# A change to a kernel

A Trainium2 kernel in raw Bass. Each change is traced through the code before it is run; then its result is given, and at the end why.

## The inputs

From the reference program:

~~~python
D_MODEL = 1024
BATCH = 1
SEQ = 512
DEPTH = 1
N_MEM = 256
D_MIX = D_MODEL
D_HYENA = D_MIX // 2
HYENA_GROUPS = 8
HYENA_ORDER = 2
D_MLSTM = D_MIX - D_HYENA
MLSTM_HEADS = 4
MLSTM_HEAD_DIM = D_MLSTM // MLSTM_HEADS
MLSTM_CHUNK = 64
FILTER_BANDS = 16
FILTER_EMB = 1 + 2 * FILTER_BANDS
FILTER_HIDDEN = 64
FILTER_DIRS = 2
FILTER_CH = HYENA_ORDER * FILTER_DIRS * D_HYENA
FILTER_OUT_SCALE = 0.05
DECAY_TARGET = 1e-2
SHORT_DECAY_PCT = 0.3
LONG_DECAY_PCT = 1.5
XATTN_HEADS = 4
XATTN_HEAD_DIM = D_MODEL // XATTN_HEADS
D_FF = 4 * D_MODEL
EPS = 1e-6
HY_COLS = (HYENA_ORDER + 1) * D_HYENA
ML_QK_COLS = 2 * D_MLSTM
ML_GATE_COLS = 4 * MLSTM_HEADS
D_IN_PROJ = HY_COLS + ML_QK_COLS + 2 * D_MLSTM + ML_GATE_COLS
CHUNK = 64
CONV_WIDTH = D_MODEL
CONV_GROUPS = 16
CONV_K = 3
LRU_WIDTH = D_MODEL
LRU_HEADS = 16
LRU_HEAD_DIM = LRU_WIDTH // LRU_HEADS
LRU_CONV_K = 4
LRU_C = 8.0
D_FF_2 = ((-(-8 * D_MODEL // 3)) + 255) // 256 * 256
RMS_EPS = 1e-6
def setup_inputs(seed=0):
    out = dict(first_inputs(seed))
    for name, value in second_inputs(seed + 1).items():
        if name != "x":
            out[name + "_2"] = value
    return out
def setup_inputs(seed=0):
    import zlib
    import numpy as np
    out = dict(_drawn_inputs(seed))
    spreads = {}
    factors = {'hy_filt_freq1': 8.0,
     'hy_filt_freq2': 8.0,
     'hy_norm_g': 4.124,
     'ml_conv_b': 4.245,
     'ml_norm_g': 3.862,
     'norm_x_g': 8.0,
     'norm_mem_g': 8.0,
     'norm_ff_g': 2.793,
     'lru_ba_2': 24.096,
     'lru_bx_2': 8.0,
     'gate_bias_2': 8.0,
     'ln2_g_2': 4.804}
    for name, (base, spread) in spreads.items():
        noise = np.random.default_rng([zlib.crc32(name.encode()), seed]).standard_normal(out[name].shape)
        drawn = base * np.exp(spread * noise) if base else spread * noise
        out[name] = jnp.asarray(drawn.astype(out[name].dtype))
    for name, factor in factors.items():
        out[name] = (out[name] * factor).astype(out[name].dtype)
    return out
~~~

## The kernel

This version passes the check below. Parts that the changes do not touch are left out, as marked.

~~~python
import math
from contextlib import ExitStack
import numpy as np
import concourse.bass as bass
from concourse import mybir
F32 = mybir.dt.float32
F32R = mybir.dt.float32r
ALU = mybir.AluOpType
ACT = mybir.ActivationFunctionType
AX = mybir.AxisListType
# ... lines 11 to 23 stand in the diff
S_VO = S_SPEC + N_SPEC
S_QK = S_VO + N_VO
S_GATE = S_QK + N_QK
S_Z = S_GATE + N_GATE
S_HY = S_Z + N_Z
S_WOUT = S_HY + 2 * N_HY
# ... lines 30 to 36 left out
N_STRIPS = S_FFN + N_FFN
E_SPEC = N_KV
E_VO = E_SPEC + N_SPEC
E_QK = E_VO + N_VO
E_GATE = E_QK + N_QK
E_Z = E_GATE + N_GATE
E_HY = E_Z + N_Z
E_WOUT = E_HY + 8
E_WQ = E_WOUT + N_SQ
E_XO = E_WQ + N_SQ
E_FF = E_XO + N_SQ
E_IN = E_FF + N_FF
# ... lines 49 to 55 stand in the diff
BLOCKS_FIRST = 3 * KT
FFN_CHUNKS = (8, 8, 6)
COLUMNS = (("mix_g", 8), ("tc0", 12), ("tc1", 12), ("tc2", 12), ("tcb", 12), ("qc0", 8), ("qc1", 8), ("qc2", 8),
           ("qcb", 8), ("gate_b", 4), ("x_g", 8), ("mem_g", 8), ("ff_g", 8), ("fin_g", 8), ("ln1_g", 8),
           ("ca0", 8), ("ca1", 8), ("ca2", 8), ("cb0", 8), ("cb1", 8), ("cb2", 8), ("cb3", 8), ("cbb", 8),
           ("ba", 8), ("bx", 8), ("lam", 8), ("gba", 8), ("gbb", 8), ("ln2_g", 8), ("fin2_g", 8),
           ("hy_g", 4), ("ml_g", 4), ("fb1", 1), ("fr1", 1), ("fb2", 1), ("fr2", 1), ("not0", 4))
# ... lines 63 to 69 left out
KB = 1024
# ... lines 71 to 75 left out
class Chain:
    def __init__(self, eng, sem):
        self.eng, self.sem, self.n, self.off = eng, sem, 0, 0
    def add(self, ins):
        ins.then_inc(self.sem, 1)
        self.n += 1
    def sync(self):
        self.eng.wait_ge(self.sem, self.off + self.n)
# ... lines 84 to 101 left out
def build(nc, A, out):
    ctx = ExitStack()
    with ctx:
        def at(name, cols, offset, dt=F32):
            return nc.alloc_sbuf_tensor_at("m_" + name, [P, cols], dt, offset=SBUF0 + offset)
        def sem(name):
            return ctx.enter_context(nc.semaphore(name))
        raw = at("raw", RING * STRIP, 0)
        w_lo = at("w_lo", RING * STRIP, 0, F32R)
        w_hi = at("w_hi", RING * STRIP, 16 * KB, F32R)
        h = at("h", KT * T, 96 * KB)
        XH = at("XH", KT * T, 64 * KB, F32R)
        XL = at("XL", KT * T, 80 * KB, F32R)
# ... lines 115 to 131 left out
        cbuf = at("cbuf", 2 * T, 188 * KB + 128)
        czA = at("czA", T, 46 * KB)
        pbuf = at("pbuf", T + 2, 192 * KB + 5632)
        W = at("W", 2 * 10 * P, 32 * KB)
        gM = at("gM", 2 * T, 42 * KB)
        gF = at("gF", 2 * T, 32 * KB)
        gA = at("gA", 2 * T, 36 * KB)
        gE = at("gE", 2 * T, 108 * KB)
        gX = at("gX", 2 * T, 112 * KB)
        gY = at("gY", 2 * T, 116 * KB)
# ... lines 142 to 149 stand in the diff
        mem_sq = at("mem_sq", KT * MEM, 64 * KB)
        NH = at("NH", KT * MEM, 160 * KB, F32R)
        NL = at("NL", KT * MEM, 168 * KB, F32R)
        K = at("K", KT * MEM, 48 * KB)
        V = at("V", 2 * D, 56 * KB)
        Q = at("Q", KT * T, 136 * KB)
        PR = at("PR", 2 * TT * MEM, 112 * KB)
        PT = at("PT", 2 * T, 120 * KB)
# ... lines 158 to 177 left out
        s0 = at("s0", T, small + 9760)
        s1 = at("s1", T, small + 11808)
        acc = at("acc", T, small + 13856)
        misc = at("misc", 80, small + 15904)
        def col(name, k=0, rows=P):
            return const[0:rows, COL[name] + k:COL[name] + k + 1]
        def dcol(name, k):
            return const[:, bass.ds(k + COL[name], 1)]
        ps = ctx.enter_context(nc.psum_tensor("ps", [P, 8, T], F32))
        def tile(buf, k):
            return buf[:, k * T:(k + 1) * T]
# ... lines 189 to 193 left out
        def f(ap):
            return ap.bitcast(F32)
        landed = [sem(f"landed{i}") for i in range(RING)]
        hi_ready = sem("hi_ready")
        lo_ready = sem("lo_ready")
        pe_done = sem("pe_done")
# ... lines 200 to 207 left out
        dchain = sem("dchain")
# ... lines 209 to 228 left out
        z_conv = sem("z_conv")
# ... lines 230 to 243 left out
        m_out = sem("m_out")
        m_outused = sem("m_outused")
        n_inv = sem("n_inv")
        n_root = sem("n_root")
        y_ready = sem("y_ready")
# ... lines 249 to 254 stand in the diff
        mem_sqr = sem("mem_sqr")
        mem_col = sem("mem_col")
        s_done = sem("s_done")
        s_max = sem("s_max")
        s_exp = sem("s_exp")
# ... lines 260 to 282 left out
        def causal(n):
            d, j = n // TT % 2, n % TT
            return slice(0, (j + 1) * P) if d else slice(j * P, T)
        def weights(n, tt=None):
            d, j, r = n // TT % 2, n % TT, causal(n)
            at0 = P * (10 + j * (j + 1) // 2) if d else P * (TT * j - j * (j - 1) // 2)
            if tt is None:
                return W[:, at0:at0 + r.stop - r.start]
# ... lines 291 to 293 left out
        def _(sp):
# ... lines 295 to 298 left out
            full, rest = divmod(N_STRIPS - RING, RING)
            with sp.Fori(0, full) as i:
                for u in range(RING):
                    sp.wait_ge(pe_done, i * RING + u + 1)
# ... lines 303 to 305 left out
            for u in range(rest):
                n = RING + full * RING + u
                sp.wait_ge(pe_done, n - RING + 1)
# ... lines 309 to 314 left out
        def _(pool):
            def low(slot):
                c = slice(slot * STRIP, (slot + 1) * STRIP)
                nc.gpsimd.tensor_tensor(w_lo[:, c], raw[:, c], f(w_hi[:, c]), ALU.subtract).then_inc(lo_ready, 1)
            full, rest = divmod(N_STRIPS, RING)
            with pool.Fori(0, full) as i:
                for u in range(RING):
                    pool.wait_ge(hi_ready, i * RING + u + 1)
                    low(u)
            for u in range(rest):
                pool.wait_ge(hi_ready, full * RING + u + 1)
                low(u)
        @block.tensor
        def _(pe):
            def three(dst, slot, k, xh, xl, first, last):
                c = slice(slot * STRIP + k * P, slot * STRIP + (k + 1) * P)
                pe.matmul(dst, w_hi[:, c], xh, start=first, stop=False)
                pe.matmul(dst, w_hi[:, c], xl, start=False, stop=False)
                return pe.matmul(dst, w_lo[:, c], xh, start=False, stop=last)
            def strip(n, slot, bank, xh, xl, kt=KT, taken=None, needs=None, counts=None, width=T):
# ... lines 335 to 339 left out
                for k in range(kt):
                    if counts is not None:
                        pe.wait_ge(counts[0], counts[1] + (k + 1))
                    mm = three(ps[:, bank, 0:width], slot, k, xh[:, k * width:(k + 1) * width],
                               xl[:, k * width:(k + 1) * width], k == 0, k == kt - 1)
                mm.then_inc(pe_done, 1)
# ... lines 346 to 355 left out
            for n in range(N_KV):
# ... lines 357 to 359 left out
                elif n % 2:
# ... lines 361 to 365 left out
                    for mt in range(2):
                        for k in range(KT):
# ... lines 368 to 371 left out
                            mm = pe.matmul(dst, NL[:, a], both[0][:, :, k, :], start=False, stop=(k == KT - 1))
                    mm.then_inc(pe_done, 2)
                if n == 0:
                    pe.wait_ge(mem_sqr, 1)
                    for k in range(KT):
                        mm = pe.matmul(ps[:, 7, 0:MEM], ones, mem_sq[:, k * MEM:(k + 1) * MEM],
                                       start=(k == 0), stop=(k == KT - 1))
                    mm.then_inc(norm_all, 1)
# ... lines 380 to 382 left out
                if n == 3:
                    pe.wait_ge(norm_rstd, 1)
                    for mt in range(2):
                        mm = pe.matmul(ps[:, 6, mt:mt + 1], rstd[0:1, mt * P:(mt + 1) * P], ones[0:1, 0:1],
                                       start=True, stop=True)
                    mm.then_inc(mem_col, 1)
                if n in TAPS_AFTER:
# ... lines 390 to 396 left out
                    for g in range(4):
                        mm = pe.matmul(ps[:, 4 + g, :], hid[0:64, tt * P:(tt + 1) * P],
                                       w3[0:64, g * T:(g + 1) * T], start=True, stop=True)
                    mm.then_inc(f_tap, 1)
            pe.wait_ge(evac, E_SPEC)
            pe.wait_ge(f_pair, 2 * TT)
            for s in range(N_SPEC):
# ... lines 404 to 407 left out
                for part in range(2 if s < 4 else 1):
                    for o in range(2):
                        for k in range(TT):
                            mm = three(ps[:, (s % 2) * 4 + part * 2 + o, :], n % RING, part * TT + k,
                                       tap(part, 0, o * TT + k), tap(part, 1, o * TT + k), k == 0, k == TT - 1)
                mm.then_inc(pe_done, 1)
# ... lines 414 to 416 left out
            def transposed(bank, b):
                for tt in range(TT):
                    mm = pe.transpose(ps[:, bank, tt * P:(tt + 1) * P], cbuf[:, b * T + tt * P:b * T + (tt + 1) * P],
# ... lines 420 to 433 left out
            def z_turn(m):
                pe.wait_ge(z_conv, m + 1)
                if m:
                    pe.wait_ge(z_kept, m)
                else:
                    pe.wait_ge(vo_kept, N_VO)
                transposed(4, 0).then_inc(z_turned, 1)
            def blocks(first, end):
                for b in range(first, end):
# ... lines 443 to 449 left out
                    mm = three(ps[:, 2 + m % 2, :], n % RING, k, tile(XH, k), tile(XL, k), k == 0, k == KT - 1)
                    if k == KT - 1:
                        mm.then_inc(pe_done, 1)
            blocks(0, BLOCKS_FIRST)
            pe.wait_ge(g_rows, 1)
            for q, src in enumerate((gA, gE)):
                if q:
                    pe.wait_ge(g_em, 1)
                for d in range(2):
                    for tt in range(TT):
                        c = q * 32 + (d * TT + tt) * 4
                        mm = pe.transpose(ps[:, 7, c:c + 4], src[0:4, d * T + tt * P:d * T + (tt + 1) * P],
                                          ident[0:4, 0:4])
            mm.then_inc(g_cols, 1)
            pe.wait_ge(qk_free, N_QK + 2)
# ... lines 465 to 471 left out
            def outputs(unit):
# ... lines 473 to 478 left out
                for tt in range(TT):
                    js = range(tt, TT) if d else range(tt + 1)
                    for j in js:
                        v = (hd * TT + j) * (P + 1)
                        mm = pe.matmul(ps[:, 6 + tt // 2, (tt % 2) * 256:(tt % 2) * 256 + P + 1],
                                       weights(unit * TT + j, tt), VX[:, v:v + P + 1],
                                       start=(j == js[0]), stop=(j == js[-1]))
                mm.then_inc(m_out, 1)
# ... lines 487 to 499 left out
            z_turn(N_Z - 1)
            outputs(7)
            def back(first, tiles, count0):
                for q in range(4):
                    b = 6 + q % 2
                    if q >= 2:
                        pe.wait_ge(mixed, count0 + q - 1)
                    for tt in range(TT):
                        c = (first + q) * T + tt * P
# ... lines 509 to 543 stand in the diff
            pe.wait_ge(ld_h, 16)
            square(S_WOUT, E_WOUT, XH, XL, N_SQ)
            norm(2)
            square(S_WQ, E_WQ, YH, YL, N_SQ, (x_ready, KT))
            def scores(hd):
                if hd >= 2:
                    pe.wait_ge(s_exp, TT * (hd - 1))
                for tt in range(TT):
                    for dt in range(2):
                        c = 2 * hd + dt
                        mm = pe.matmul(ps[:, (hd % 2) * 6 + tt // 2, (tt % 2) * MEM:(tt % 2 + 1) * MEM],
                                       Q[:, c * T + tt * P:c * T + (tt + 1) * P], K[:, c * MEM:(c + 1) * MEM],
                                       start=(dt == 0), stop=(dt == 1))
                    mm.then_inc(s_done, 1)
            pe.wait_ge(evac, E_XO)
            scores(0)
            for hd in range(4):
# ... lines 561 to 565 left out
                for mt in range(2):
                    for tt in range(TT):
                        c = (hd % 2) * TT * MEM + tt * MEM + mt * P
                        mm = pe.transpose(ps[:, 2 + mt, tt * P:(tt + 1) * P], PR[:, c:c + P], ident)
                mm.then_inc(s_t, 1)
# ... lines 571 to 573 left out
                for dt in range(2):
                    for mt in range(2):
                        c = mt * D + (2 * hd + dt) * P
                        mm = pe.matmul(ps[:, 4 + dt, :], V[:, c:c + P], PT[:, mt * T:(mt + 1) * T],
                                       start=(mt == 0), stop=(mt == 1))
                    mm.then_inc(s_o, 1)
# ... lines 580 to 592 left out
            with pe.Fori(0, 4) as i:
                for v in range(2):
                    for u in range(6):
# ... lines 596 to 604 left out
                        for g in range(2):
                            mm = three(ps[:, 4 + g, :], s, g, uH[:], uL[:], True, True)
                        mm.then_inc(pe_done, 1)
# ... lines 608 to 627 left out
        def _(act):
# ... lines 629 to 639 left out
            def root(n, dst=rstd):
                act.wait_ge(norm_inv, n + 1)
                c = slice(0, MEM if n == 0 else T)
                act.activation(dst[:, c], s0[:, c], ACT.Sqrt).then_inc(norm_rstd, 1)
# ... lines 644 to 666 left out
            for q in range(2 * TT):
                tt, o = divmod(q, 2)
                act.wait_ge(f_sd, q + 1)
                for kind in range(2):
                    ins = act.activation(tap(kind, 0, o * TT + tt), tile(sd[q % 2], kind), ACT.Copy)
                    if kind:
                        ins.then_inc(f_hi, 1)
                    else:
                        ins.then_inc(achain, 1)
# ... lines 676 to 681 left out
            for s in range(N_SPEC):
                ahead(S_SPEC + s)
                act.wait_ge(pe_done, S_SPEC + s + 1)
                for part in range(2 if s < 4 else 1):
                    for o in range(2):
                        dst = HB[:, o * T:(o + 1) * T] if s == 4 else tile((Hc, Hs)[part], o * TT + s)
                        ins = act.activation(dst, ps[:, (s % 2) * 4 + part * 2 + o, :], ACT.Copy)
                        if o == 1 and (part == 1 or s == 4):
                            ins.then_inc(evac, 1)
                        else:
                            ins.then_inc(achain, 1)
# ... lines 693 to 711 left out
            act.wait_ge(qk_free, N_QK + 2)
# ... lines 713 to 738 left out
            act.wait_ge(z_conv, N_Z)
            act.wait_ge(m_row, 8)
            act.dma_start(skip[:], A["skip"]).then_inc(ld_skip, 16)
# ... lines 742 to 744 left out
            act.activation(misc[:, 0:16], misc[:, 16:32], ACT.Sqrt).then_inc(n_root, 1)
# ... lines 746 to 748 left out
            act.activation(misc[:, 0:32], misc[:, 32:64], ACT.Sqrt).then_inc(n_root, 1)
            act.wait_ge(mixed, 8)
# ... lines 751 to 755 left out
            def exps(hd):
# ... lines 757 to 760 left out
                for tt in range(TT):
                    c = b * TT * MEM + tt * MEM
                    act.activation(PR[:, c:c + MEM], ps[:, b * 6 + tt // 2, (tt % 2) * MEM:(tt % 2 + 1) * MEM],
                                   ACT.Exp, bias=misc[:, b * 16 + 4 + tt:b * 16 + 5 + tt], scale=1.0 / 16,
                                   accum_out=misc[:, b * 16 + 8 + tt:b * 16 + 9 + tt]).then_inc(s_exp, 1)
# ... lines 766 to 774 left out
            act.activation(misc[:, 8:16], misc[:, 0:8], ACT.Exp, scale=-1.0).then_inc(sp_exp, 1)
# ... lines 776 to 778 left out
            with act.Fori(0, 4) as i:
                for v in range(2):
                    for u in range(6):
# ... lines 782 to 790 left out
                        if u == 4:
                            act.wait_ge(lru_q, i * 2 + (v + 1))
                            act.activation(t2[10][:], s0[:], ACT.Sqrt).then_inc(lru_r, 1)
# ... lines 794 to 796 left out
            with act.Fori(0, KT) as m:
                for u in range(4):
                    ahead_in(m, 4, S_MG + u)
                    if u % 2 == 0:
                        act.wait_ge(mg_in, m * 2 + (u // 2 + 1))
                        act.activation((s0, s1)[u // 2][:], (s0, s1)[u // 2][:], ACT.Sigmoid).then_inc(mg_sig, 1)
# ... lines 803 to 822 left out
        def _(dve):
            ch = Chain(dve, dchain)
            def split(dh, dl, src, scale, done, n_done=1):
                ch.add(dve.tensor_scalar(dh, src, scale, None, ALU.mult))
                ch.sync()
                dve.scalar_tensor_tensor(dl, src, scale, f(dh), ALU.mult, ALU.subtract).then_inc(done, 1)
            def norm_start(n):
# ... lines 830 to 832 left out
                dve.reciprocal(s0[:], s1[:]).then_inc(norm_inv, 1)
# ... lines 834 to 862 left out
            def sums_and_differences(tt):
                dve.wait_ge(f_tap, tt + 1)
                for o in range(2):
# ... lines 866 to 880 left out
                    dve.tensor_tensor(tile(sd[q % 2], 1), s0[:], s1[:], ALU.subtract).then_inc(f_sd, 1)
# ... lines 882 to 884 left out
            def low_taps(q):
# ... lines 886 to 889 left out
                dve.tensor_tensor(tap(1, 1, k), tile(sd[q % 2], 1), f(tap(1, 0, k)), ALU.subtract).then_inc(f_pair, 1)
# ... lines 891 to 902 left out
            dve.reciprocal(s0[:, 0:MEM], s1[:, 0:MEM]).then_inc(norm_inv, 1)
            dve.wait_ge(norm_rstd, 1)
            for n in range(N_KV):
                dve.wait_ge(pe_done, n + 1)
# ... lines 907 to 914 left out
                if n == 3:
                    dve.wait_ge(mem_col, 1)
                    dve.tensor_copy(misc[:, 0:2], ps[:, 6, 0:2]).then_inc(f_mem, 1)
# ... lines 918 to 933 left out
            dve.wait_ge(pe_done, S_VO)
            ch.add(dve.memset(pbuf[:], 0.0))
            ch.add(dve.memset(VX[:].rearrange("p (a c) -> p a c", c=P + 1)[:, :, P:P + 1], 1.0))
            ch.sync()
            for u in range(N_VO):
                dve.wait_ge(pe_done, S_VO + u + 1)
                if u >= 2:
                    dve.wait_ge(t_done, u - 1)
                dve.tensor_tensor(cbuf[:, (u % 2) * T:(u % 2 + 1) * T], ps[:, u % 4, :], rstd[:], ALU.mult
                                  ).then_inc(evac, 1)
            dve.wait_ge(t_done, N_VO)
            with ch.loop(N_QK // 4, 8) as i:
                for u in range(4):
                    m = i * 4 + u
                    dve.wait_ge(pe_done, i * 4 + (S_QK + u + 1))
                    dve.tensor_tensor(pbuf[:, 1:T + 1], ps[:, u, :], rstd[:], ALU.mult).then_inc(evac, 1)
                    dve.wait_ge(evac, i * 4 + (E_QK + u + 1))
                    ch.add(dve.tensor_scalar(s0[:], pbuf[:, 1:T + 1], dcol("qc1", m), dcol("qcb", m),
                                             ALU.mult, ALU.add))
                    ch.sync()
                    ch.add(dve.scalar_tensor_tensor(s1[:], pbuf[:, 0:T], dcol("qc0", m), s0[:], ALU.mult, ALU.add))
                    ch.sync()
                    dve.wait_ge(qk_free, i * 4 + (u + 1))
                    dve.scalar_tensor_tensor(cbuf[:, (u % 2) * T:(u % 2 + 1) * T], pbuf[:, 2:T + 2],
                                             dcol("qc2", m), s1[:], ALU.mult, ALU.add).then_inc(conv, 1)
                    dve.wait_ge(conv, i * 4 + (u + 1))
            dve.wait_ge(qk_free, N_QK + 2)
            def z_convolved(m):
                dve.wait_ge(pe_done, S_Z + m + 1)
                if m:
                    dve.wait_ge(z_conv, m)
                dve.tensor_tensor(pbuf[:, 1:T + 1], ps[:, 2 + m % 2, :], rstd[:], ALU.mult).then_inc(evac, 1)
                dve.wait_ge(evac, E_Z + m + 1)
                ch.add(dve.tensor_scalar(czA[:], pbuf[:, 1:T + 1], col("tc1", m), col("tcb", m), ALU.mult, ALU.add))
                ch.sync()
                ch.add(dve.scalar_tensor_tensor(cbuf[:, T:2 * T], pbuf[:, 0:T], col("tc0", m), czA[:],
                                                ALU.mult, ALU.add))
# ... lines 971 to 978 stand in the diff
                q = slice(32 * d, 32 * d + 4)
                ch.add(dve.tensor_tensor(gF[g, d * T:(d + 1) * T], ps[q, 0, :], rstd[q, :], ALU.mult))
                q = slice(64 + 32 * d, 68 + 32 * d)
                ins = dve.tensor_tensor(gA[g, d * T:(d + 1) * T], ps[q, 0, :], rstd[q, :], ALU.mult)
                if d:
                    ins.then_inc(evac, 1)
                else:
                    ch.add(ins)
# ... lines 987 to 989 left out
            for d in range(2):
                for buf, k in ((gF, d), (gA, 2 + d)):
                    x = buf[g, d * T:(d + 1) * T]
                    ch.add(dve.tensor_scalar(x, x, col("gate_b", k, 4), None, ALU.add))
# ... lines 994 to 997 left out
            ch.add(dve.scalar_tensor_tensor(gY[g, :], gF[g, :], 0.0, gX[g, :], ALU.min, ALU.subtract))
# ... lines 999 to 1005 left out
            ch.add(dve.tensor_tensor(gA[g, :], gA[g, :], gF[g, :], ALU.subtract))
# ... lines 1007 to 1016 left out
            dve.tensor_copy(misc[:, 0:64], ps[:, 7, 0:64]).then_inc(g_colsv, 1)
# ... lines 1018 to 1036 left out
            def outputs(unit):
# ... lines 1038 to 1040 left out
                den, inv = misc[:, 64:68], misc[:, 72:76]
# ... lines 1042 to 1051 left out
                for tt in range(TT):
                    c = slice(tt * P, (tt + 1) * P)
                    r = misc[:, 72 + tt:73 + tt]
                    if d == 0:
                        ins = dve.tensor_scalar(acc[:, c], num[:, tt, 0:P], r, None, ALU.mult)
                    else:
                        ins = dve.scalar_tensor_tensor(acc[:, c], num[:, tt, 0:P], r, acc[:, c], ALU.mult, ALU.add)
                    if tt < TT - 1:
                        ch.add(ins)
                ins.then_inc(m_outused, 1)
# ... lines 1062 to 1071 left out
                ch.add(dve.tensor_reduce(sums[:, hd * TT:(hd + 1) * TT], acc[:].rearrange("p (a c) -> p a c", a=TT),
                                         AX.X, ALU.add))
            arg(0)
            for n in range(STEPS):
# ... lines 1076 to 1081 left out
                    outputs(n // TT - 1)
                for m in range(3, N_Z):
                    if min(first_step((m + 1) * KT) + 1, STEPS - 1) == n:
                        z_convolved(m)
            def tview(first, tt):
# ... lines 1087 to 1100 stand in the diff
            ch.sync()
            dve.reciprocal(misc[:, 16:32], misc[:, 16:32]).then_inc(n_inv, 1)
            dve.wait_ge(n_root, 1)
            for hd in range(4):
                o = tile(TM, 12 + hd).rearrange("p (a c) -> p a c", a=TT)
                r = misc[:, hd * TT:(hd + 1) * TT].rearrange("p (a c) -> p a c", c=1).to_broadcast([P, TT, P])
                ins = dve.tensor_tensor(o, o, r, ALU.mult)
                if hd < 3:
                    ch.add(ins)
            ins.then_inc(y_ready, 1)
# ... lines 1111 to 1124 stand in the diff
                    ch.add(dve.tensor_tensor(s1[:], zs, hs, ALU.mult))
                    ch.add(dve.tensor_tensor(ta, zc, hs, ALU.mult))
                    dve.tensor_tensor(tb, zs, tile(HB, o) if j == 0 else hc, ALU.mult).then_inc(evac, 1)
                    ch.sync()
                    dve.wait_ge(evac, E_HY + o * TT + j + 1)
# ... lines 1130 to 1136 stand in the diff
                    ch.add(dve.tensor_tensor(tile(QL, b), s0[:], f(tile(QH, b)), ALU.subtract))
# ... lines 1138 to 1158 stand in the diff
            dve.reciprocal(misc[:, 32:64], misc[:, 0:32]).then_inc(n_inv, 1)
            dve.wait_ge(n_root, 2)
            for tt in range(TT):
                r = misc[:, tt * 8:(tt + 1) * 8].rearrange("p (j g c) -> p j g c", j=4, c=1).to_broadcast([P, 4, 2, 64])
                zg = tview(0, tt).rearrange("p j (g c) -> p j g c", g=2)
                ins = dve.tensor_tensor(zg, zg, r, ALU.mult)
                if tt < TT - 1:
                    ch.add(ins)
# ... lines 1167 to 1173 stand in the diff
                with ch.loop(2, 12) as i:
                    for u in range(4):
                        hm = h[:, bass.ds(i * (4 * T) + u * T, T)]
                        dve.wait_ge(pe_done, i * 4 + (first_s + u + 1))
                        dve.tensor_tensor(hm, hm, ps[:, u, :], ALU.add).then_inc(evac, 1)
                        dve.wait_ge(evac, i * 4 + (first_e + u + 1))
                        ch.sync()
                        split(dh[:, bass.ds(i * (4 * T) + u * T, T)], dl[:, bass.ds(i * (4 * T) + u * T, T)], hm,
# ... lines 1182 to 1188 left out
            with dve.Fori(0, 2) as i:
                for u in range(4):
                    dve.wait_ge(pe_done, i * 4 + (S_WQ + u + 1))
                    dve.tensor_tensor(Q[:, bass.ds(i * (4 * T) + u * T, T)], ps[:, u, :], rstd[:], ALU.mult
                                      ).then_inc(evac, 1)
            def maxima(hd):
# ... lines 1195 to 1197 left out
                for b in range(2):
                    ch.add(dve.tensor_reduce(misc[:, m + 2 * b:m + 2 * b + 2],
                                             ps[:, (hd % 2) * 6 + b, :].rearrange("p (a c) -> p a c", a=2),
                                             AX.X, ALU.max))
                ch.sync()
                dve.tensor_scalar(misc[:, m + 4:m + 8], misc[:, m:m + 4], -1.0 / 16, None, ALU.mult
                                  ).then_inc(s_max, 1)
            def outputs_pair(hd):
                for dt in range(2):
                    k = 2 * hd + dt
                    dve.wait_ge(s_o, k + 1)
                    split(tile(XH, k), tile(XL, k), ps[:, 4 + dt, :], 1.0, o_pair)
            maxima(0)
            for hd in range(4):
# ... lines 1212 to 1217 left out
                for tt in range(TT):
                    c = hd % 2 * TT * MEM + tt * MEM
                    x = PR[:, c:c + MEM]
                    ins = dve.tensor_scalar(x, x, misc[:, m + 12 + tt:m + 13 + tt], None, ALU.mult)
                    if tt < TT - 1:
                        ch.add(ins)
                ins.then_inc(s_prob, 1)
# ... lines 1225 to 1260 left out
            def hidden_chunk(c):
                with ch.loop(2, 8) as i:
                    for u in range(4):
                        dve.wait_ge(pe_done, c * 16 + i * 4 + (S_FF + u + 1))
# ... lines 1265 to 1272 left out
            with ch.loop(3, 16) as c:
                hidden_chunk(c)
                with dve.Fori(0, 2) as i:
                    for u in range(4):
                        hm = h[:, bass.ds(i * (4 * T) + u * T, T)]
                        dve.wait_ge(pe_done, c * 16 + i * 4 + (S_FF + 8 + u + 1))
# ... lines 1279 to 1282 left out
            with ch.loop(2, 6 * 4) as i:
                for u in range(4):
# ... lines 1285 to 1287 left out
                    dve.wait_ge(pe_done, i * 4 + (S_FF + n + 1))
# ... lines 1289 to 1307 left out
            dve.reciprocal(s0[:], s1[:]).then_inc(norm_inv, 1)
# ... lines 1309 to 1313 left out
            with ch.loop(4, 2 * 18) as i:
                for v in range(2):
                    mt = i * 2 + v
                    to = bass.ds(i * (2 * T) + v * T, T)
                    def result(w):
                        dve.wait_ge(pe_done, i * 12 + (S_IN + v * 6 + w + 1))
# ... lines 1320 to 1335 left out
                    dve.wait_ge(pe_done, i * 12 + (S_IN + v * 6 + 3))
# ... lines 1337 to 1356 left out
                    dve.tensor_tensor(AL[:, to], t2[2][:], f(AH[:, to]), ALU.subtract).then_inc(a_ready, 1)
# ... lines 1358 to 1360 left out
                    dve.scalar_tensor_tensor(s0[:], s0[:], 1.0, t2[9][:], ALU.add, ALU.mult).then_inc(lru_q, 1)
# ... lines 1362 to 1376 left out
            with ch.loop(KT, 3) as mt:
                for u in range(4):
                    buf = (s0, s1)[u // 2]
                    dve.wait_ge(pe_done, mt * 4 + (S_MG + u + 1))
# ... lines 1381 to 1400 left out
            for size in FFN_CHUNKS:
                with ch.loop(size // 2, 4) as i:
                    for u in range(4):
                        dve.wait_ge(pe_done, i * 4 + (s + u + 1))
                        if u % 2 == 0:
                            dve.tensor_tensor(t2[u // 2][:], ps[:, u, :], rstd[:], ALU.mult).then_inc(evac, 1)
                            continue
                        dve.tensor_tensor(s0[:], ps[:, u, :], rstd[:], ALU.mult).then_inc(evac, 1)
                        dve.wait_ge(evac, i * 4 + (e + u + 1))
                        dve.wait_ge(act_out, i * 2 + (done + u // 2 + 1))
                        ch.add(dve.tensor_tensor(s1[:], s0[:], t2[u // 2][:], ALU.mult))
                        ch.sync()
                        to = bass.ds(i * (2 * T) + (u // 2) * T, T)
                        split(FH[:, to], FL[:, to], s1[:], 1.0, hidden)
                        dve.wait_ge(hidden, i * 2 + (32 + done + u // 2 + 1))
                s, e, done = s + 2 * size, e + 2 * size, done + size
                with dve.Fori(0, 2) as i:
                    for u in range(4):
                        hm = h[:, bass.ds(i * (4 * T) + u * T, T)]
                        dve.wait_ge(pe_done, i * 4 + (s + u + 1))
# ... lines 1421 to 1428 left out
            ch.sync()
            dve.sem_inc(norm_sum, 1)
            norm(6, 7)
            for k in range(KT):
                dve.scalar_tensor_tensor(tile(h, k), tile(h, k), col("fin2_g", k), rstd[:], ALU.mult, ALU.mult
# ... lines 1434 to 1458 stand in the diff
    w = np.float32(2 * math.pi / T) * np.arange(T, dtype=np.float32)[:, None]
    bands = np.linspace(1e-4, 15, 16, dtype=np.float32)[None, :]
    arg = (bands * w).astype(np.float32).astype(np.float64)
    feat = np.concatenate([t, np.cos(arg), -np.sin(arg)], axis=1).astype(np.float32)
    ends = [math.log(1e-2) / x for x in (1.5, 0.3)]
    deltas = np.linspace(ends[0], ends[1], T, dtype=np.float32)
    decay = np.exp(-(t * np.abs(deltas)[None, :]).astype(np.float64)).astype(np.float32)
    return spec, order, feat, decay
def kernel(**inputs):
    import concourse.bacc as _bacc
    from concourse.bass_utils import run_bass_kernel_spmd as _run
    x = {k: np.asarray(v) for k, v in inputs.items()}
    x = {k: (v[0] if v.ndim > 1 else v) for k, v in x.items()}
    spec, order, feat, decay = _tables()
    def strips(w, kt=8):
        k, n = w.shape
        s = w.reshape(k // P, P, n // P, P).transpose(2, 1, 0, 3).reshape(n // P, P, k)
        if k < STRIP:
            s = np.concatenate([s, np.zeros((n // P, P, STRIP - k), w.dtype)], axis=2)
        return s
    w_in = x["w_in"]
    gates = np.zeros((D, P), np.float32)
    for at, g in ((0, 1), (32, 3), (64, 0), (96, 2)):
        gates[:, at:at + 4] = w_in[:, 3584 + 4 * g:3584 + 4 * g + 4]
    parts = [strips(x["xa_wk"]), strips(x["xa_wv"]), spec,
             strips(w_in[:, 2560:3584]), strips(w_in[:, 1536:2560]), strips(gates), strips(w_in[:, 0:1536]),
             order, order, strips(x["w_out"]), strips(x["xa_wq"]), strips(x["xa_wo"])]
# ... lines 1486 to 1488 left out
    for m in range(KT):
        lru = np.zeros((P, STRIP), np.float32)
        for g, w in enumerate((x["lru_wa_2"], x["lru_wx_2"])):
# ... lines 1492 to 1495 left out
    parts.append(np.stack([ga, woa, gb, wob], axis=1).reshape(-1, P, STRIP))
# ... lines 1497 to 1499 left out
    at = 0
# ... lines 1501 to 1557 left out
~~~

## The check

Each version is built for the chip and then run in the instruction-level simulator with its race detector on. The run must end, and the outputs must be finite and agree with the reference within bounds. A version can fail by a data race, a semaphore race, a deadlock, NaN or inf, wrong values, a read of memory that it has not written, or a refusal by the build. The simulator fills memory that was never written with NaN and refuses most reads of bytes that still belong to an earlier tile.

## Change 1, to the kernel above

~~~diff
--- before.py
+++ after.py
@@ -11,13 +11,14 @@
 P = 128
 T = 512
 TT = T // P
+HALF = T // 2
 D = 1024
 KT = D // P
 MEM = 256
 EPS = 1e-6
 RING = 4
 STRIP = 8 * P
-N_SPEC, N_VO, N_QK, N_GATE, N_Z, N_HY = 5, 8, 8, 1, 12, 8
+N_SPEC, N_VO, N_QK, N_GATE, N_Z, N_HY = 5, 8, 8, 1, 12, 4
 N_KV, N_SQ, N_FF, N_IN, N_MG, N_FFN = 16, 8, 64, 48, 32, 68
 S_KV = 0
 S_SPEC = S_KV + N_KV
@@ -49,7 +50,7 @@
 E_MG = E_IN + N_IN
 E_WO2 = E_MG + N_MG
 E_FFN = E_WO2 + N_SQ
-HY_ORDER = [("F", 0), ("F", 1), ("I", 0), ("F", 2), ("I", 1), ("F", 3), ("I", 2), ("I", 3)]
+HY_ORDER = (("F", 0), ("F", 1), ("F", 2), ("I", 0), ("F", 3), ("I", 1), ("I", 2), ("I", 3))
 TAPS_AFTER = (3, 6, 9, 13)
 STEPS = 4 * 2 * TT
 BLOCKS = N_Z * KT
@@ -142,8 +143,8 @@
         sel = at("sel", 4 * P, 192 * KB + 3584)
         ZH = at("ZH", TT * T, 136 * KB + 128, F32R)
         ZL = at("ZL", TT * T, 144 * KB + 128, F32R)
-        QH = at("QH", 4 * T, 120 * KB, F32R)
-        QL = at("QL", 4 * T, 128 * KB, F32R)
+        QH = at("QH", 8 * T, 120 * KB, F32R)
+        QL = at("QL", 8 * T, 32 * KB, F32R)
         skip = at("skip", 2 * T, 192 * KB + 3584)
         ftmp = at("ftmp", 2 * T, 188 * KB + 128)
         memf = at("memf", KT * MEM, 152 * KB)
@@ -249,6 +250,7 @@
         y_back = sem("y_back")
         mixed = sem("mixed")
         z_ready = sem("z_ready")
+        freq = sem("freq")
         p_ready = sem("p_ready")
         i_used = sem("i_used")
         mem_ready = sem("mem_ready")
@@ -509,35 +511,39 @@
                         mm = pe.transpose(ps[:, b, tt * P:(tt + 1) * P], TM[:, c:c + P], ident)
                     mm.then_inc(y_back, 1)
             for o in range(2):
-                pe.wait_ge(z_ready, TT * (o + 1))
+                pe.wait_ge(z_ready, 2 * (o + 1))
                 if o == 0:
                     pe.wait_ge(m_w, STEPS)
                     pe.wait_ge(evac, E_HY)
                 for q, (kind, j) in enumerate(HY_ORDER):
-                    n = S_HY + o * N_HY + q
+                    n = S_HY + o * N_HY + (2 if kind == "I" else 0) + j // 2
                     pe.wait_ge(lo_ready, n + 1)
                     if o == 0 and q == 2:
                         pe.wait_ge(y_ready, 1)
                         back(12, 4, 0)
+                    b = (j % 2) * 2
                     if kind == "F":
                         if o or j >= 2:
                             pe.wait_ge(evac, E_HY + o * TT + j - 1)
                         for part in range(2):
-                            for k in range(TT):
-                                mm = three(ps[:, (j % 2) * 2 + part, :], n % RING, part * TT + k,
-                                           tile(ZH, k), tile(ZL, k), k == 0, k == TT - 1)
+                            half = (part + j // 2) % 2
+                            for k in range(2):
+                                mm = three(ps[:, b + part, :], n % RING, b * 2 + part * 2 + k,
+                                           tile(ZH, half * 2 + k), tile(ZL, half * 2 + k), k == 0, k == 1)
+                        mm.then_inc(pe_done if j % 2 else freq, 1)
                     else:
                         pe.wait_ge(p_ready, o * TT + j + 1)
                         if j == 0:
                             pe.wait_ge(mixed, 4)
                             if o:
                                 pe.wait_ge(i_used, TT)
-                        for tt in range(TT):
-                            for part in range(2):
-                                b = (j % 2) * 2 + part
-                                mm = three(ps[:, 4 + tt, :], n % RING, part * TT + tt, tile(QH, b), tile(QL, b),
-                                           j == 0 and part == 0, j == 3 and part == 1)
-                    mm.then_inc(pe_done, 1)
+                        for part in range(2):
+                            half = (part + j // 2) % 2
+                            for k in range(2):
+                                mm = three(ps[:, 4 + half * 2 + k, :], n % RING, b * 2 + part * 2 + k,
+                                           tile(QH, 2 * j + part), tile(QL, 2 * j + part), j == 0, j == 3)
+                        if j % 2:
+                            mm.then_inc(pe_done, 1)
             pe.wait_ge(y_ready, 2)
             back(0, 4, 4)
             pe.wait_ge(mixed, 8)
@@ -971,8 +977,10 @@
                 ch.sync()
                 if m:
                     dve.wait_ge(z_turned, m)
-                dve.scalar_tensor_tensor(cbuf[:, 0:T], pbuf[:, 2:T + 2], col("tc2", m), cbuf[:, T:2 * T],
-                                         ALU.mult, ALU.add).then_inc(z_conv, 1)
+                ch.add(dve.scalar_tensor_tensor(cbuf[:, 0:HALF], pbuf[:, 2:HALF + 2], col("tc2", m),
+                                                cbuf[:, T:T + HALF], ALU.mult, ALU.add))
+                dve.scalar_tensor_tensor(cbuf[:, HALF:T], pbuf[:, T + 1:HALF + 1:-1], col("tc2", m),
+                                         cbuf[:, 2 * T - 1:T + HALF - 1:-1], ALU.mult, ALU.add).then_inc(z_conv, 1)
             g = slice(0, 4)
             dve.wait_ge(pe_done, S_GATE + 1)
             for d in range(2):
@@ -1087,14 +1095,21 @@
                 return TM[:, first * T:(first + 4) * T].rearrange("p (j t c) -> p j t c", j=4, t=TT)[:, :, tt, :]
             def v3(ap):
                 return ap.rearrange("p (j c) -> p j c", c=P)
-            def z_pair(tt):
-                ch.add(dve.tensor_copy(v3(tile(ZH, tt)), tview(0, tt)))
-                ch.sync()
-                dve.tensor_tensor(v3(tile(ZL, tt)), tview(0, tt), v3(f(tile(ZH, tt))), ALU.subtract
-                                  ).then_inc(z_ready, 1)
+            def z_pairs():
+                for k in range(2):
+                    for half, (x, op) in enumerate(((s0, ALU.add), (s1, ALU.subtract))):
+                        ch.add(dve.tensor_tensor(v3(x[:]), tview(0, k), tview(0, 2 + k), op))
+                    ch.sync()
+                    for half, x in enumerate((s0, s1)):
+                        ch.add(dve.tensor_copy(tile(ZH, half * 2 + k), x[:]))
+                    ch.sync()
+                    ch.add(dve.tensor_tensor(tile(ZL, k), s0[:], f(tile(ZH, k)), ALU.subtract))
+                    dve.tensor_tensor(tile(ZL, 2 + k), s1[:], f(tile(ZH, 2 + k)), ALU.subtract).then_inc(z_ready, 1)
+                    z_pairs.n += 1
+                    dve.wait_ge(z_ready, z_pairs.n)
+            z_pairs.n = 0
             dve.wait_ge(z_kept, 4)
-            for tt in range(TT):
-                z_pair(tt)
+            z_pairs()
             outputs(7)
             ch.sync()
             ch.add(dve.tensor_scalar(misc[:, 16:32], sums[:], 1.0 / P, EPS, ALU.mult, ALU.add))
@@ -1111,14 +1126,19 @@
             for q in range(4):
                 dve.wait_ge(y_back, q + 1)
                 split(tile(XH, 4 + q), tile(XL, 4 + q), ps[:, 6 + q % 2, :], col("ml_g", q), mixed)
+            def skip_product(o):
+                for tt in range(TT):
+                    ch.add(dve.tensor_tensor(tview(0, tt), tview(0, tt), v3(skip[:, o * T:(o + 1) * T]), ALU.mult))
             dve.wait_ge(z_kept, N_Z)
             ta, tb = ftmp[:, 0:T], ftmp[:, T:2 * T]
             dve.wait_ge(ld_skip, 16)
             for o in range(2):
-                for q, (kind, j) in enumerate(HY_ORDER):
-                    if kind == "I":
-                        continue
-                    dve.wait_ge(pe_done, S_HY + o * N_HY + q + 1)
+                skip_product(o)
+                for j in range(TT):
+                    if j % 2:
+                        dve.wait_ge(pe_done, S_HY + o * N_HY + j // 2 + 1)
+                    else:
+                        dve.wait_ge(freq, o * 2 + j // 2 + 1)
                     zc, zs = ps[:, (j % 2) * 2, :], ps[:, (j % 2) * 2 + 1, :]
                     hc, hs = tile(Hc, o * TT + j), tile(Hs, o * TT + j)
                     ch.add(dve.tensor_tensor(s0[:], zc, hc, ALU.mult))
@@ -1130,7 +1150,7 @@
                     ch.add(dve.tensor_tensor(s0[:], s0[:], s1[:], ALU.subtract))
                     ch.add(dve.tensor_tensor(ta, ta, tb, ALU.add))
                     ch.sync()
-                    b = (j % 2) * 2
+                    b = 2 * j
                     ch.add(dve.tensor_copy(tile(QH, b), s0[:]))
                     ch.add(dve.tensor_copy(tile(QH, b + 1), ta))
                     ch.sync()
@@ -1138,21 +1158,26 @@
                     dve.tensor_tensor(tile(QL, b + 1), ta, f(tile(QH, b + 1)), ALU.subtract).then_inc(p_ready, 1)
                     dve.wait_ge(p_ready, o * TT + j + 1)
                 dve.wait_ge(pe_done, S_HY + (o + 1) * N_HY)
-                for tt in range(TT):
-                    ch.sync()
-                    ch.add(dve.tensor_tensor(v3(s0[:]), tview(0, tt), v3(skip[:, o * T:(o + 1) * T]), ALU.mult))
-                    ch.sync()
-                    dve.tensor_tensor(s1[:], s0[:], ps[:, 4 + tt, :], ALU.add).then_inc(i_used, 1)
-                    dve.wait_ge(i_used, o * TT + tt + 1)
-                    ch.add(dve.tensor_tensor(tview(0, tt), v3(s1[:]), tview(4 + 4 * o, tt), ALU.mult))
-                    ch.sync()
-                    if o == 0:
-                        z_pair(tt)
-                    else:
-                        ch.add(dve.tensor_tensor(v3(s0[:]), tview(0, tt), tview(0, tt), ALU.mult))
+                for k in range(2):
+                    for tt, x in ((k, s0), (2 + k, s1)):
+                        ch.add(dve.tensor_tensor(v3(x[:]), v3(ps[:, 4 + k, :]), tview(0, tt), ALU.add))
+                    ch.sync()
+                    for x, op in ((s0, ALU.add), (s1, ALU.subtract)):
+                        dve.tensor_tensor(x[:], x[:], ps[:, 6 + k, :], op).then_inc(i_used, 1)
+                    dve.wait_ge(i_used, o * TT + 2 * k + 2)
+                    for tt, x in ((k, s0), (2 + k, s1)):
+                        ch.add(dve.tensor_tensor(tview(0, tt), v3(x[:]), tview(4 + 4 * o, tt), ALU.mult))
+                    ch.sync()
+                    if o:
+                        for tt, x in ((k, s0), (2 + k, s1)):
+                            ch.add(dve.tensor_tensor(v3(x[:]), tview(0, tt), tview(0, tt), ALU.mult))
                         ch.sync()
-                        ch.add(dve.tensor_reduce(misc[:, tt * 8:(tt + 1) * 8],
-                                                 s0[:].rearrange("p (a c) -> p a c", a=8), AX.X, ALU.add))
+                        for tt, x in ((k, s0), (2 + k, s1)):
+                            ch.add(dve.tensor_reduce(misc[:, tt * 8:(tt + 1) * 8],
+                                                     x[:].rearrange("p (a c) -> p a c", a=8), AX.X, ALU.add))
+                        ch.sync()
+                if o == 0:
+                    z_pairs()
             ch.sync()
             ch.add(dve.tensor_scalar(misc[:, 0:32], misc[:, 0:32], 1.0 / 64, EPS, ALU.mult, ALU.add))
             ch.sync()
@@ -1167,7 +1192,18 @@
             ins.then_inc(y_ready, 1)
             for q in range(4):
                 dve.wait_ge(y_back, 4 + q + 1)
-                split(tile(XH, q), tile(XL, q), ps[:, 6 + q % 2, :], col("hy_g", q), mixed)
+                b = 6 + q % 2
+                halves = ((0, ps[:, b, 0:HALF]), (HALF, ps[:, b, T - 1:HALF - 1:-1]))
+                for at0, src in halves:
+                    ch.add(dve.tensor_scalar(XH[:, q * T + at0:q * T + at0 + HALF], src, col("hy_g", q), None, ALU.mult))
+                ch.sync()
+                for at0, src in halves:
+                    c = slice(q * T + at0, q * T + at0 + HALF)
+                    ins = dve.scalar_tensor_tensor(XL[:, c], src, col("hy_g", q), f(XH[:, c]), ALU.mult, ALU.subtract)
+                    if at0:
+                        ins.then_inc(mixed, 1)
+                    else:
+                        ch.add(ins)
             def residual(first_s, first_e, gain, dh, dl):
                 ch.sync()
                 ch.add(dve.memset(acc[:], 0.0))
@@ -1434,25 +1470,25 @@
                                          ).then_inc(y_final, 1)
 def _tables():
     n = np.arange(T)[:, None]
-    k = np.arange(T)[None, :]
+    k = np.concatenate([np.arange(0, T, 2), np.arange(1, T, 2)])[None, :]
     ang = 2 * np.pi * ((n * k) % (2 * T)) / (2 * T)
     cos, sin = np.cos(ang), np.sin(ang)
-    alt = np.where(np.arange(T) % 2 == 0, 1.0, -1.0)
-    cos_nyq, sin_nyq = cos.copy(), sin.copy()
-    cos_nyq[:, 0] = alt
-    sin_nyq[:, 0] = alt
-    weight = np.full((T, 1), 2.0 / (2 * T))
-    weight[0] = 1.0 / (2 * T)
-    inv_c, inv_s = cos * weight, sin * 2.0 / (2 * T)
-    inv_s[0] = alt / (2 * T)
+    cos_nyq = cos.copy()
+    cos_nyq[:, 0] = np.where(np.arange(T) % 2 == 0, 1.0, -1.0)
+    m = 2 * np.arange(HALF)[:, None] + 1
+    ang = 2 * np.pi * ((m * k) % (4 * T)) / (4 * T)
+    z_cos, z_sin = np.cos(ang), np.sin(ang)
+    z_sin[:, 0] = np.where(np.arange(HALF) % 2 == 0, 1.0, -1.0)
+    weight = np.full((T, 1), 1.0 / T)
+    weight[0] = 0.5 / T
+    inverse = (z_cos.T * weight, z_sin.T * weight)
     def blk(mat, r, c):
         return mat[r * P:(r + 1) * P, c * P:(c + 1) * P]
     zero = np.zeros((P, P))
     spec = [[blk(cos, k_, s) for k_ in range(TT)] + [blk(sin, k_, s) for k_ in range(TT)] for s in range(TT)]
     spec.append([blk(cos_nyq, k_, 0) for k_ in range(TT)] + [zero] * TT)
-    fwd = [[blk(cos, k_, j) for k_ in range(TT)] + [blk(sin_nyq, k_, j) for k_ in range(TT)] for j in range(TT)]
-    inv = [[blk(inv_c, j, t) for t in range(TT)] + [blk(inv_s, j, t) for t in range(TT)] for j in range(TT)]
-    order = [{"F": fwd, "I": inv}[kind][j] for kind, j in HY_ORDER]
+    order = [[blk(part, t_, j) for j in pair for part in (z_cos, z_sin) for t_ in range(2)] for pair in ((0, 1), (2, 3))]
+    order += [[blk(part, j, t_) for j in pair for part in inverse for t_ in range(2)] for pair in ((0, 1), (2, 3))]
     pack = lambda strips: np.stack([np.concatenate(s, axis=1) for s in strips]).astype(np.float32)
     spec, order = pack(spec), pack(order)
     t = np.linspace(0.0, 1.0, T, dtype=np.float32)[:, None]
~~~

### Trace

**Step 1. Hunks, in order.**
- Constants: adds `HALF` = 256; `N_HY` 8→4, so `S_WOUT` and later strips drop by 8. `E_WOUT = E_HY + 8` stays.
- `HY_ORDER` reordered.
- `QH` becomes 8·T (120–136 KB); `QL` becomes 8·T at 32 KB (32–48 KB).
- New semaphore `freq`.
- PE hyena loop: halved contractions, new strip index, banks 0–3 and 4–7, increments on `freq` and `pe_done`.
- `z_convolved`: two halves, the second reversed.
- `z_pairs` replaces `z_pair`; uses `s0`, `s1`, `ZH`, `ZL`, `z_ready`.
- `skip_product`, new DVE waits, `b = 2 * j`.
- Combination of banks 4–7, `i_used`, gate, squares.
- `mixed` split by halves, second reversed.
- `_tables`: folded cosine and sine tables.

**Step 2. Strip counts.** Does `n = S_HY + o*N_HY + (2 if I) + j//2` agree with the packing? For o=0 the order F0,F1,F2,I0,F3,I1,I2,I3 uses strips 0,0,1,2,1,2,3,3. `pe_done` rises at F1, F3, I1, I3, hence for strips 0,1,2,3 in that order; I0 opens strip 2 early but does not count. `order` holds 2+2 strips of 2·2·2 = 8 blocks, sent twice: 8 strips. Removing 8 preserves every later slot modulo 4. The block index `b*2 + part*2 + k` is 0–3 for even j and 4–7 for odd j, matching `for j in pair for part ... for t_`.

**Step 3. Memory of QL.** `W` covers 32–42 KB, `gM` 42–46, `czA` 46–48. `w_hi` ends at 32 KB and `K` starts at 48 KB, so the 16 KB fits between them. The first QL write follows `dve.wait_ge(freq, 1)`, posted by a PE matmul issued after `outputs(7)` and after `pe.wait_ge(m_w, STEPS)`. Matmuls complete in program order, so W's readers have finished. `czA` is DVE's own; arguments in `gM` feed steps counted by `m_w`. QH's new half is the old QL space, and `ZH` starts at 136 KB + 128. No live overlap appears in printed lines.

**Step 4. z_convolved.** Old output i read `pbuf[2+i]`. For i = 256..511 these are 258..513; `T + 1:HALF + 1:-1` walks 513 down to 258. `2*T - 1:T + HALF - 1:-1` walks 1023 down to 768. Both are 256 long, within 514 and 1024 columns, and a step of −1 is a legal VectorE step. Only the second op posts `z_conv`; can PE read the first half early? The Trainium skill, on the tensor engine page, makes DVE strict FIFO, and both halves run there in order, the post being on the later one. The write follows `z_turned`, so the previous transpose is finished.

**Step 5. z_pairs.** For k=0: s0 = block0+block2, s1 = block0−block2; k=1 likewise with blocks 1 and 3. Position 256+n holds time 511−n, so these are x[n] ± x[511−n]. The syncs separate the s writes, the ZH copies and the ZL subtractions. `z_ready` gets one per k: 2, then 4, matching `2 * (o + 1)`. Is overwriting s0 at k=1 safe while `ZL,k` may still read it? The wait is on the later `ZL,2+k` op, which follows it in the FIFO. At o=0's end `pe_done` S_HY+4 already proves PE has left ZH; the gated `tview` writes are synced.

**Step 6. Transform.** With θ = π(2n+1)k/1024, time 511−n gives πk−θ: cosine gains (−1)^k, sine −(−1)^k. Even k needs sum with cosine and difference with sine; odd k swaps. `half = (part + j // 2) % 2` gives 0,1 for j<2 and 1,0 for j≥2, agreeing with k sorted even first. The half-sample phase is on both input and output, so it cancels. Slot 0's sine is the alternating Nyquist row; `HB` is still column 0, weight 0.5/T. `spec` uses the same permuted k, so Hc and Hs match rows.

**Step 7. Inverse banks.** Each j gives one part to half 0 and one to half 1. Every bank 4–7 therefore sees one `three` per j, with start at j=0 and stop at j=3; one group per bank, no cleared bits in the middle. DVE forms s0 = S + skip·z, s1 = S + skip·z', then + and − bank 6+k. Each instruction has one PSUM input. `i_used` reaches 2,4 then 6,8; PE's `i_used, TT` at o=1 follows all four bank reads.

**Step 8. Waits.** DVE j=0..3 waits freq 1, pe_done +1, freq 2, pe_done +2. PE F2 needs evac E_HY+1, F3 E_HY+2; at o=1 F0 needs E_HY+3, the last use of banks 0–1. I0 needs `p_ready` 1, available before DVE waits for F2. F3 needs j=1 evacuated, which depends only on F1. No circle. `back(12,4,0)` still comes at q=2, and DVE serves its four `mixed` before asking for `freq`.

**Step 9. ACT's strips.** Could hi-splitting stall? The ACT lines around `n_root` are left out; at q=2 PE now has one hyena strip done instead of two, so strips up to S_HY+4 can land. PE needs only strip S_HY+1 before `y_ready` 1. What ACT insists on before the first root is unseen and no fault is printed.

**Step 10. Skip and mixed.** `skip_product` multiplies tview in place after z_pairs read it and after `ld_skip`; the syncs in the j loop precede its use. z is otherwise needed only through ZH. Squares on o=1 follow a sync, and tt = k, 2+k covers all eight-column groups. `mixed`: source 511..256 restores time order into columns 256..511; XH is synced before XL, and the increment is on the last op, so PE cannot retake the bank early.

**Step 11. Weighing.** Nothing printed fails. The riskiest new access is QL over `W` and `gM`; it is closed by `dve.wait_ge(freq, o * 2 + j // 2 + 1)` together with `pe.wait_ge(m_w, STEPS)`. The residual risks are the unseen ACT lines and builder support for reversed slices. The forecast is a pass.

Verdict before the run: it passes the check (chance of passing: 83 in 100).

### Result

The version passed the check.

## Why change 1 passed

A near version failed with a data race:

~~~text
RaceCondition: Single-core race (core 0)
WRITE(m_QH_87) without proper synchronization with prior op READ(m_QH_87) which is PE instruction #1599, but this WRITE is only synchronized with PE instructions through #1593.
Prior Instruction I-1975 :  PE Matmult out=[dt.float32@ps_set+2560:[[4096, 128], [1, 512]]] in=[dt.float32r@m_QH_87_set:[[2048, 128], [1, 512]], dt.float32r@m_w_lo_50_set+128:[[4096, 128], [1, 128]]] start_tensor_calc=False stop_tensor_calc=False tile_size=(128, 128) tile_position=(0, 0) 
Current Instruction I-6324 : DVE TensorCopy wait:S[dchain]>=287 out=[dt.float32r@m_QH_87_set:[[2048, 128], [1, 512]]] in=[dt.float32@m_s0_126_set:[[512, 128], [1, 512]]]  update:S[dchain]++1
~~~

From that version to this one:

~~~diff
--- before.py
+++ after.py
@@ -144,6 +144,6 @@
         ZH = at("ZH", TT * T, 136 * KB + 128, F32R)
         ZL = at("ZL", TT * T, 144 * KB + 128, F32R)
-        QH = at("QH", 4 * T, 120 * KB, F32R)
-        QL = at("QL", 4 * T, 128 * KB, F32R)
+        QH = at("QH", 8 * T, 120 * KB, F32R)
+        QL = at("QL", 8 * T, 32 * KB, F32R)
         skip = at("skip", 2 * T, 192 * KB + 3584)
         ftmp = at("ftmp", 2 * T, 188 * KB + 128)
@@ -542,5 +542,5 @@
                             for k in range(2):
                                 mm = three(ps[:, 4 + half * 2 + k, :], n % RING, b * 2 + part * 2 + k,
-                                           tile(QH, b + part), tile(QL, b + part), j == 0, j == 3)
+                                           tile(QH, 2 * j + part), tile(QL, 2 * j + part), j == 0, j == 3)
                         if j % 2:
                             mm.then_inc(pe_done, 1)
@@ -1151,5 +1151,5 @@
                     ch.add(dve.tensor_tensor(ta, ta, tb, ALU.add))
                     ch.sync()
-                    b = (j % 2) * 2
+                    b = 2 * j
                     ch.add(dve.tensor_copy(tile(QH, b), s0[:]))
                     ch.add(dve.tensor_copy(tile(QH, b + 1), ta))
~~~

The likeliest place to break is reuse of `QH` and `QL` now that `HY_ORDER` puts `("F", 2)` before `("I", 0)`. For j=2, VectorE waits only for `dve.wait_ge(freq, o * 2 + j // 2 + 1)`, which F2 posts. I0 is issued after F2, so this wait says nothing about I0's reads.

The near version kept four tiles and `b = (j % 2) * 2`, so j=2 wrote the tiles of j=0. Its message fits. The read is of tile 0, with output offset 2560 = 5·512 (bank 5) and `w_lo` offset 128 (block 1). That is the sixth matmul of I0. PE was ordered only through #1593, likely F2's last matmul, and #1599 is six later. The message names the pair; that the write is j=2's copy is read from the code.

Here `tile(QH, 2 * j + part)` and `b = 2 * j` give each j its own pair among eight tiles, so no tile is rewritten within one o. Between o=0 and o=1, `dve.wait_ge(pe_done, S_HY + (o + 1) * N_HY)` waits for I3. The Trainium skill's tensor engine page has matmuls complete in program order, so I0 to I3 are done.

The earlier kernel was safe with four tiles because I0 preceded F2, whose `pe_done` VectorE awaited.

The trace in hindsight. The forecast was right, but its reasons miss the main risk. Step 3 places the enlarged `QH` and `QL` in memory and orders them after older users. Step 8 follows the waits for deadlock and banks 0–3. Neither asks whether VectorE at j=2 overwrites what I0 still reads, nor uses `2 * j`. Step 11 therefore names `QL` over `W` and `gM` as the riskiest access instead of tile reuse.

Step 3's link between `gM` and `m_w` and step 9's ACT order rest on left-out lines. The pass settles, for the build and simulator, that the reversed slices are accepted and that ACT does not stall. It settles nothing about the chip; not run there.

To carry over. When a reorder puts a later producer step's trigger ahead of an earlier consumer on PE, recheck every rotating buffer: the wait on that trigger no longer covers the consumer, so count tiles against steps in flight.
